# A change to a kernel

A Trainium2 kernel in raw Bass. Each change is traced through the code before it is run; then its result is given, and at the end why.

## The inputs

From the reference program:

~~~python
D_MODEL = 1024
BATCH = 1
SEQ = 256
DEPTH = 2
N_HEADS = 16
HEAD_DIM = D_MODEL // N_HEADS
D_FF = 4 * D_MODEL
N_A_LAYERS = DEPTH // 2
N_B_LAYERS = DEPTH - N_A_LAYERS
MOBA_BLOCK = 256
MOBA_TOPK = 3
MOBA_Q_CHUNK = 16
FOX_Q_BLOCK = 128
RMS_EPS = 1e-6
NEG_INF = -1e30
DEPTH_2 = 1
EXPAND = 2
D_MIX = EXPAND * D_MODEL
D_SSD = D_MIX // 2
D_MLA = D_MIX - D_SSD
SSD_HEAD_DIM = 64
SSD_HEADS = D_SSD // SSD_HEAD_DIM
SSD_GROUPS = 2
SSD_HPG = SSD_HEADS // SSD_GROUPS
SSD_STATE = 128
CONV_WIDTH = 4
CHUNK = 128
MLA_HEADS = 8
QK_NOPE = 64
QK_ROPE = 32
QK_DIM = QK_NOPE + QK_ROPE
V_HEAD = D_MLA // MLA_HEADS
Q_LORA = 384
KV_LORA = 256
ROPE_THETA = 10000.0
Q_BLOCK = 128
D_FF_2 = 2816
N_MOD = 9
EPS = 1e-6
D_CONV = D_SSD + 2 * SSD_GROUPS * SSD_STATE
IN_WIDTHS = (D_SSD, D_SSD, SSD_GROUPS * SSD_STATE, SSD_GROUPS * SSD_STATE,
             SSD_HEADS, Q_LORA, KV_LORA, QK_ROPE)
D_IN_PROJ = sum(IN_WIDTHS)
IN_SPLITS = tuple(int(v) for v in np.cumsum(IN_WIDTHS)[:-1])
def setup_inputs(seed=0):
    out = dict(first_inputs(seed))
    for name, value in second_inputs(seed + 1).items():
        if name != "x":
            out[name + "_2"] = value
    return out
def setup_inputs(seed=0):
    import zlib
    import numpy as np
    out = dict(_drawn_inputs(seed))
    spreads = {}
    factors = {'attn_norm': 8.0,
     'kv_norm': 8.0,
     'mlp_norm': 3.275,
     'final_norm': 2.708,
     'conv_b_2': 7.442,
     'd_skip_2': 7.442,
     'ssd_norm_w_2': 3.302,
     'q_norm_w_2': 8.0,
     'kv_norm_w_2': 3.142,
     'mla_norm_w_2': 3.257,
     'norm_ffn2_2': 3.438}
    for name, (base, spread) in spreads.items():
        noise = np.random.default_rng([zlib.crc32(name.encode()), seed]).standard_normal(out[name].shape)
        drawn = base * np.exp(spread * noise) if base else spread * noise
        out[name] = __import__('jax').numpy.asarray(drawn.astype(out[name].dtype))
    for name, factor in factors.items():
        out[name] = (out[name] * factor).astype(out[name].dtype)
    return out
~~~

## The kernel

This version passes the check below. Parts that the changes do not touch are left out, as marked.

~~~python
from contextlib import ExitStack
import numpy as np
import concourse.bass as bass
from concourse import mybir
ALU = mybir.AluOpType
ACT = mybir.ActivationFunctionType
AX_X = mybir.AxisListType.X
F32 = mybir.dt.float32
F32R = mybir.dt.float32r
I32 = mybir.dt.int32
U32 = mybir.dt.uint32
P = 128
S = 256
TT = S // P
D = 1024
CT = D // P
H = 16
DH = D // H
# ... lines 19 to 29 left out
SEG = S + P
Z0, XBC0, TAIL0 = 0, D, 2560
TAILW = 16 + QL + KVL + ROPE
DT0, CQ0, CKV0, KR0 = 0, 16, 16 + QL, 16 + QL + KVL
# ... lines 34 to 48 stand in the diff
U_TAIL = U_FFN1 + N_FFN
U_Z = U_TAIL + 4
U_UQ = U_Z + 4
U_UKV = U_UQ + 2
U_XBC = U_UKV + 2
U_OUT = U_XBC + 6
U_FFN2 = U_OUT + 8
U_END = U_FFN2 + N_FFN
# ... lines 57 to 59 left out
MLP_BODY = 3
FFN_BODY = 2
STAGES = ["attn0", "o0", "mlp0", "kv", "q", "o1", "mlp1", "ffn1", "mix", "lat", "mla", "ssd", "ffn2"]
PAIRS = {s: 3 if s == "lat" else 4 for s in STAGES}
PAIR0 = {s: sum(PAIRS[r] for r in STAGES[:i]) for i, s in enumerate(STAGES)}
# ... lines 65 to 68 left out
TBANK = [4, 6, 5, 7]
ROWS_A = [("attn_norm", 16), ("mlp_norm", 16), ("kv_norm", 8), ("norm_ffn1_2", 8), ("norm_mix_2", 8),
          ("norm_ffn2_2", 8), ("ssd_norm_w_2", 8), ("mla_norm_w_2", 8), ("q_norm_w_2", 3), ("kv_norm_w_2", 2),
          ("c_2", 8), ("conv_b_2", 12)]
ROWS_B = [("b_ada_2", 72), ("conv_w_2", 48)]
COL_A = {n: sum(k for _, k in ROWS_A[:i]) for i, (n, _) in enumerate(ROWS_A)}
COL_B = {n: sum(k for _, k in ROWS_B[:i]) for i, (n, _) in enumerate(ROWS_B)}
NA = sum(k for _, k in ROWS_A)
NB = sum(k for _, k in ROWS_B)
# ... lines 78 to 81 left out
def build(nc, t_in, out):
    g = t_in
    with ExitStack() as ctx:
# ... lines 85 to 89 left out
        whi = sb("whi", [P, RING, UNIT], F32R)
        wlo = sb("wlo", [P, RING, UNIT], F32R)
        x = sb("x", [P, TT, D])
        xn = sb("xn", [P, TT, D])
        ah = sb("ah", [P, CT, S], F32R)
        al = sb("al", [P, CT, S], F32R)
        bh = sb("bh", [P, CT, S], F32R)
        bl = sb("bl", [P, CT, S], F32R)
        hh = sb("hh", [P, MLP_BODY, 2, S], F32R)
        hl = sb("hl", [P, MLP_BODY, 2, S], F32R)
# ... lines 100 to 103 left out
        ident = sb("ident", [P, P])
# ... lines 105 to 107 left out
        cum = sb("cum", [P, S])
        vA = sb("vA", [P, NA])
        vB = sb("vB", [P, NB])
# ... lines 111 to 125 left out
        sm = sb("sm", [P, 8, TT * H])
        rowh = sb("rowh", [P, S], F32R)
        rowl = sb("rowl", [P, S], F32R)
        rowf = sb("rowf", [P, S])
        trig = sb("trig", [P, 4, 2 * TT * 16])
        posi = sb("posi", [P, TT], I32)
        ps = ctx.enter_context(nc.psum_tensor("ps", [P, 8, 512], F32))
# ... lines 133 to 139 left out
        qx = st[:, 0:4096].rearrange("p (h n) -> p h n", h=H)
        vt = st[:, 4096:6144].rearrange("p (t n) -> p t n", t=TT)
        kx = st[:, 6144:10240].rearrange("p (h n) -> p h n", h=H)
        aslot = st[:, 6144:6144 + ADA_RING * D].rearrange("p (b n) -> p b n", b=ADA_RING)
        aacc = st[:, 6144 + ADA_RING * D:6144 + (ADA_RING + 1) * D]
        rows = aacc.rearrange("p (j n) -> p j n", j=CT)
# ... lines 146 to 161 left out
        rB = gB[:, 0:S]
        rdiag = wflat[:, 1024:1024 + S].rearrange("p (t n) -> p t n", t=TT)
# ... lines 164 to 172 left out
        w_used = sem("w_used")
# ... lines 174 to 177 left out
        rrow_ps = sem("rrow_ps")
# ... lines 179 to 182 left out
        rows_T = sem("rows_T")
        vecs = sem("vecs")
# ... lines 185 to 190 left out
        in_hi = sem("in_hi")
        in_ready = sem("in_ready")
        dstep = sem("dstep")
        astep = sem("astep")
        pstep = sem("pstep")
        qk_copied = sem("qk_copied")
        tok_copied = sem("tok_copied")
        scored = sem("scored")
        krow_done = sem("krow_done")
# ... lines 200 to 205 left out
        f_copied = sem("f_copied")
        maxed = sem("maxed")
        exped = sem("exped")
# ... lines 209 to 225 left out
        f_done = sem("f_done")
# ... lines 227 to 230 left out
        lf_done = sem("lf_done")
        crow_ps = sem("crow_ps")
# ... lines 233 to 237 left out
        tok_copied2 = sem("tok_copied2")
# ... lines 239 to 276 left out
        qkv = tiles(g["moba_w_qkv"][0])
        foxq = tiles(g["fox_w_q"][0])
        wo = [tiles(g["w_o"][l]) for l in range(2)]
        wkv = tiles(g["w_kv"])
# ... lines 281 to 288 left out
        def slot(n):
            return n % RING
        def w_view(buf, s, kn, n):
            return buf[:, s, 0:kn * n].rearrange("p (c n) -> p c n", c=kn)
        def bank(b, n=512):
# ... lines 294 to 310 stand in the diff
            return dst[0:DH, 4 * quad + 1:4 * quad + 4:2]
        def unit_size(n):
            if U_TAIL <= n < U_Z:
                return 2 * TAILW
            if U_UQ <= n < U_XBC:
                return 768 if n == U_UQ + 1 else 2 * 768
# ... lines 317 to 319 left out
        def _(sp):
            for t in range(TT):
                sp.dma_start(x[:, t], g["x"][0, t * P:(t + 1) * P, :]).then_inc(x_landed, 16)
            def load(n, s, src, land=None):
# ... lines 324 to 326 left out
                sp.dma_start(w_view(raw, s, kn, w), src).then_inc(w_landed[s], 16)
            def a_units(n0, w, col0, count):
                for u in range(count):
                    load(n0 + u, slot(n0 + u), w[:, :, col0 + u * AW:col0 + (u + 1) * AW])
            def d_units(n0, w, k0, count, cols):
                for u in range(count):
                    load(n0 + u, slot(n0 + u), w[:, k0 + 2 * u:k0 + 2 * u + 2, cols])
# ... lines 334 to 356 left out
            def ffn_step(n0, k, i, j):
                gate_w, up_w, down_w = ffn[k]
                n = n0 + 2 + 3 * j
                col = i * (FFN_BODY * AW) + (j + 1) * AW
# ... lines 361 to 374 stand in the diff
            d_units(U_TAIL, win, 0, 4, slice(TAIL0, TAIL0 + TAILW))
            d_units(U_Z, win, 0, 4, slice(Z0, Z0 + D))
            load(U_UQ, slot(U_UQ), uq[:, 0:2, :])
            load(U_UQ + 1, slot(U_UQ + 1), uq[:, 2:3, :])
# ... lines 379 to 391 left out
        def _(pool):
            G = nc.gpsimd
            n = [0]
            def link(ins):
                n[0] += 1
                ins.then_inc(pstep, 1)
                pool.wait_ge(pstep, n[0])
# ... lines 399 to 402 left out
            G.tensor_copy(identr[:], ident[:]).then_inc(ident_done, 1)
# ... lines 404 to 419 left out
            for h in range(H):
                slope = float(np.float32(2.0 ** (-8.0 * (h + 1) / H)))
                G.tensor_scalar(kx[one, h], kx[one, h], slope * DH ** 0.5, None, ALU.mult).then_inc(krow_done, 1)
# ... lines 423 to 440 left out
        def _(act):
            A = nc.scalar
            done = [0]
            def split(n, s, size=UNIT):
                act.wait_ge(w_landed[s], landed(n, s))
                if not isinstance(n, int) or n >= RING:
                    act.wait_ge(w_used, used(n))
                A.activation(whi[:, s, 0:size], raw[:, s, 0:size], ACT.Copy).then_inc(w_hi, 1)
# ... lines 449 to 458 left out
            def splits(upto):
                while done[0] <= upto:
                    split(done[0], slot(done[0]), unit_size(done[0]))
                    done[0] += 1
# ... lines 463 to 469 left out
            def gained(stage_name, dst, gain, shift=None, npairs=4, bank_of=TBANK, ntiles=CT, first=0):
                for j in range(first, npairs):
                    act.wait_ge(tr_done, TR0[stage_name] + j + 1)
                    if stage_name == "q":
                        act.wait_ge(in_ready, PAIR0["kv"] + j + 1)
# ... lines 475 to 482 left out
                    ins.then_inc(in_hi, 1)
            def scale_rows(idx):
                act.wait_ge(r_ready, idx + 1)
                A.activation(xn[:, 1], x[:, 1], ACT.Copy, scale=newt[:, 2, 1:2]).then_inc(xn1_done, 1)
            def gate_copy(k, factor):
                act.wait_ge(gate_ps, k + 1)
                A.activation(gB[:, 0:512], bank(5), ACT.Copy, scale=factor)
# ... lines 490 to 497 stand in the diff
                    act.wait_ge(p_tr, hg - 1)
                b = h % 2
                A.activation(pb[:, b, 0:P], src(b)[:, 0:P], ACT.Exp, bias=nmx[:, b, 0:1], scale=scale,
                             accum_out=rs[:, 0, h:h + 1])
                A.activation(pb[:, b, P:SEG], src(b)[:, P:SEG], ACT.Exp, bias=nmx[:, b, 1:2], scale=scale,
                             accum_out=rs[:, 1, h:h + 1]).then_inc(exped, 1)
            def p_copy(hg, h):
                act.wait_ge(p_tr, hg + 1)
                if h >= 2:
                    act.wait_ge(pv_done, hg - 1)
                A.activation(pt[:, h % 2], bank(2 + h % 2, SEG), ACT.Copy).then_inc(p_copied, 1)
            def heads(h0, count, src, scale):
                for h in range(count):
                    head_exp(h0 + h, h, src, scale)
# ... lines 512 to 526 stand in the diff
                A.activation(dst, banks(b0, dst.shape[1]), ACT.Copy, scale=newt[:, 2, 0:1]).then_inc(tok_copied, 1)
            def chunk(cs, used_units, b, silu, buf):
                cs1 = cs + 1
                act.wait_ge(w_used, used_units)
# ... lines 531 to 533 left out
                if silu:
                    A.activation(hr, bank(b), ACT.Silu).then_inc(gated, 1)
                    act.wait_ge(h_sq, cs1)
                    A.activation(hh[:, buf].rearrange("p c n -> p (c n)"), hs, ACT.Copy).then_inc(h_hi, 1)
                else:
                    A.activation(hr, bank(b), ACT.Relu).then_inc(gated, 1)
                    act.wait_ge(gated, cs1)
                    A.activation(hh[:, buf].rearrange("p c n -> p (c n)"), hr, ACT.Square).then_inc(h_hi, 1)
# ... lines 542 to 567 left out
            col = lambda tab, cols, name, off=0: (lambda c: tab[:, cols[name] + off + c:cols[name] + off + c + 1])
            def load_rows(tbl, names, row0):
                for name, k in names:
# ... lines 571 to 575 left out
                    act.dma_start(rows[row0[name]:row0[name] + k, tbl, :], src).then_inc(landed_, 16)
# ... lines 577 to 582 left out
            act.wait_ge(vecs, 1)
# ... lines 584 to 596 left out
            act.dma_start(nB[:], bass.AP(g["final_norm"].tensor, 0, [[0, P], [1, D]])).then_inc(nb_landed, 16)
            splits(6)
            act.wait_ge(vecs, 2)
# ... lines 600 to 626 stand in the diff
            mlp(U_MLP1, CHUNK0["mlp1"])
            splits(U_FFN1 + 1)
            square(4)
# ... lines 630 to 641 left out
            act.wait_ge(w_used, TOK_END[2])
            A.activation(tail[:, 0], banks(0, TAILW), ACT.Copy).then_inc(tail_act, 1)
# ... lines 644 to 651 left out
            A.activation(sm[:, 2], sm[:, 1], ACT.Exp).then_inc(sp_exp, 1)
            A.activation(aexp[:], hb[:, 2], ACT.Exp).then_inc(al_exp, 1)
            act.wait_ge(sp_one, 2)
            A.activation(sm[:, 4], sm[:, 3], ACT.Ln).then_inc(sp_ln, 1)
# ... lines 656 to 658 left out
            for t in range(TT):
                act.wait_ge(w_used, TOK_END[3])
# ... lines 661 to 665 left out
            act.wait_ge(w_used, U_UKV)
            A.activation(qtok[:, 0], banks(4, 768), ACT.Copy).then_inc(mq_tok, 1)
            for half in range(2):
                act.wait_ge(w_used, U_UKV + 1 + half)
# ... lines 670 to 672 left out
                A.activation(vm[:, 0].rearrange("p (h n) -> p h n", h=HM)[:, 4 * half:4 * half + 4],
                             src[:, :, NOPE:192], ACT.Copy).then_inc(mq_tok, 1)
            splits(U_XBC + 1)
            for u in range(6):
# ... lines 677 to 679 left out
                for q in range(2):
                    c = 2 * u + q
                    ins = A.activation(conv_buf(u)[:, q], ps[:, u % 3, q * S:(q + 1) * S], ACT.Identity,
                                       scale=conv_w(3, c), bias=vA[:, COL_A["conv_b_2"] + c:COL_A["conv_b_2"] + c + 1])
# ... lines 684 to 686 left out
                dst = xsT[:, 2 * u:2 * u + 2] if u < 4 else bc[:, 2 * (u - 4):2 * (u - 4) + 2]
# ... lines 688 to 727 left out
        def _(dve):
# ... lines 729 to 731 left out
            def link(ins):
                n[0] += 1
                ins.then_inc(dstep, 1)
                dve.wait_ge(dstep, n[0])
            def split(u, s, size=UNIT):
# ... lines 737 to 740 left out
                V.tensor_tensor(wlo[:, s, 0:size], raw[:, s, 0:size], whi[:, s, 0:size].bitcast(F32),
                                ALU.subtract).then_inc(w_lo, 1)
            def splits(upto):
                while done[0] <= upto:
                    split(done[0], slot(done[0]), unit_size(done[0]))
                    done[0] += 1
# ... lines 747 to 763 left out
            def norm_row(j, k):
                dve.wait_ge(sq_done, 2 * j + 2)
                r = rstd(2, D, r_ready)
# ... lines 767 to 775 stand in the diff
                V.tensor_scalar(xn[:, 0], x[:, 0], r[:, 0:1], None, ALU.mult).then_inc(xn_done, 1)
            def flat(a):
                return a.rearrange("p c n -> p (c n)")
            def gained(stage_name, hi, lo, gain, shift=None, npairs=4, bank_of=TBANK, ntiles=CT, first=0):
                for j in range(first, npairs):
                    dve.wait_ge(in_hi, PAIR0[stage_name] + j + 1)
                    for q in range(min(2, ntiles - 2 * j)):
# ... lines 783 to 787 left out
                        else:
                            if j >= 2 and q == 0:
                                dve.wait_ge(in_ready, PAIR0[stage_name] + j - 1)
                            ins = V.tensor_scalar(tmp2[:, j % 2, q * S:(q + 1) * S], src, gain(c), shift(c),
                                                  ALU.mult, ALU.add)
                    if shift is not None:
                        link(ins)
                        ins = V.tensor_tensor(flat(lo[:, 2 * j:2 * j + 2]), tmp2[:, j % 2],
                                              flat(hi[:, 2 * j:2 * j + 2]).bitcast(F32), ALU.subtract)
# ... lines 797 to 806 stand in the diff
                ins.then_inc(qk_copied, 1)
            def tok_copy(idx, b0, dst):
                dve.wait_ge(w_used, TOK_END[idx])
                V.tensor_scalar(dst, banks(b0 + 2, dst.shape[1]), newt[:, 2, 1:2], None, ALU.mult).then_inc(tok_copied2, 1)
            def head_max(hg, h, src, scale):
                b = h % 2
                V.reduce_max(mx[:, b, 0:1], src[:, 0:P], AX_X)
                link(V.reduce_max(mx[:, b, 1:2], src[:, P:SEG], AX_X))
                if h >= 2:
                    dve.wait_ge(exped, hg - 1)
                V.tensor_scalar(nmx[:, b], mx[:, b], -scale, None, ALU.mult).then_inc(maxed, 1)
            def o_half(hg, count, half):
                dve.wait_ge(exped, hg)
                hs_ = slice(half * count // 2, (half + 1) * count // 2)
                link(V.reciprocal(rinv[:, :, hs_], rs[:, :, hs_]))
                dve.wait_ge(pv_done, hg)
                w = D // count
                for t in range(TT):
                    V.tensor_tensor(xn[:, t, half * 512:half * 512 + 512].rearrange("p (h n) -> p h n", n=w),
# ... lines 826 to 833 stand in the diff
                    w = pb[:, h % 2]
# ... lines 835 to 849 stand in the diff
                    head_max(h0 + h, h, bank(h % 2, SEG), scale)
                    if h == count // 2 + 2:
                        o_half(h0 + count // 2, count, 0)
                o_half(h0 + count, count, 1)
            def residual_wait(idx, t):
                if t == 0:
                    dve.wait_ge(half_done, idx + 1)
                else:
                    dve.wait_ge(w_used, RES_END[idx])
            def residual(idx):
                for t in range(TT):
                    residual_wait(idx, t)
                    for v, done_ in ((0, x_half), (1, x_ready)):
                        xv = x[:, t, v * 512:v * 512 + 512]
                        V.tensor_tensor(xv, xv, bank(2 * t + v), ALU.add).then_inc(done_, 1)
# ... lines 865 to 886 left out
            def chunk(cs, b, silu, buf):
# ... lines 888 to 890 left out
                if silu:
                    V.tensor_tensor(hs, hr, bank(b + 1), ALU.mult).then_inc(h_sq, 1)
# ... lines 893 to 941 left out
            def ada_out(b0, count):
                w0 = COL_B["b_ada_2"] + CT * b0
                dve.wait_ge(a_red, b0 + count)
                V.tensor_tensor(modT[:].rearrange("p k n -> p (k n)")[:, CT * b0:CT * (b0 + count)],
                                     ps[:, 7, CT * b0:CT * (b0 + count)], vB[:, w0:w0 + CT * count], ALU.add).then_inc(a_out, 1)
# ... lines 947 to 958 left out
            def log1p(k):
                dve.wait_ge(sp_exp, k)
                V.tensor_scalar(sm[:, 3], sm[:, 2], 1.0, None, ALU.add).then_inc(sp_one, 1)
# ... lines 962 to 967 left out
            def rows_lo(k):
                dve.wait_ge(crow_hi, k)
                V.tensor_tensor(rowl[0:H], rowf[0:H], rowh[0:H].bitcast(F32), ALU.subtract).then_inc(crow_done, 1)
# ... lines 971 to 974 left out
            na = COL_A["mlp_norm"]
            dve.wait_ge(rows_T, 1)
            V.tensor_copy(vA[:, 0:na], bank(1, na)).then_inc(vecs, 1)
            dve.wait_ge(vecs, 1)
            gained("attn0", ah, al, gcol("attn_norm"), npairs=2)
            splits(0)
            gained("attn0", ah, al, gcol("attn_norm"), first=2)
# ... lines 982 to 1037 stand in the diff
            norm_sq(3, 1)
            mlp(U_MLP1, CHUNK0["mlp1"], ADA0, ADA1)
            for k, normw in enumerate(("norm_ffn1_2", "norm_mix_2", "norm_ffn2_2")):
                modulation(k, normw)
            gate_diag(0)
            splits(U_FFN1 + 1)
# ... lines 1044 to 1081 left out
            dve.wait_ge(w_used, TOK_END[2])
# ... lines 1083 to 1214 left out
        def _(pe):
            T = nc.tensor
            def unit_wait(n):
                if isinstance(n, int):
                    pe.wait_ge(w_lo, n + 1)
                else:
                    pe.wait_ge(w_lo, n[1] * 6 + (n[0] + 1))
            def a_unit(n, s, b, xh, xl, stage_name=None):
                unit_wait(n)
                wh, wl = w_view(whi, s, CT, AW), w_view(wlo, s, CT, AW)
                for m in range(AW // P):
                    o = ps[:, b, m * S:(m + 1) * S]
                    for c in range(CT):
                        if stage_name and m == 0 and c % 2 == 0:
                            pe.wait_ge(in_ready, PAIR0[stage_name] + c // 2 + 1)
                        wmh, wml = wh[:, c, m * P:(m + 1) * P], wl[:, c, m * P:(m + 1) * P]
                        T.matmul(o, wmh, xh[:, c], start=(c == 0), stop=False)
# ... lines 1232 to 1237 stand in the diff
                for t in range(TT):
                    tt = slice(t * P, (t + 1) * P)
                    for k in range(2):
                        for a_, w_, end in ((xh, wh, False), (xh, wl, False), (xl, wh, k == 1)):
# ... lines 1242 to 1244 left out
                    ins.then_inc(half_done if t == 0 else w_used, 1)
            def d_unit(n, s, b0, kn, width, xh, xl, c0, first, last, stage_name=None):
                unit_wait(n)
                wh, wl = w_view(whi, s, kn, width), w_view(wlo, s, kn, width)
                for k in range(kn):
                    c = c0 + k
                    if stage_name and c % 2 == 0:
                        pe.wait_ge(in_ready, PAIR0[stage_name] + c // 2 + 1)
                    for t in range(TT):
                        tt = slice(t * P, (t + 1) * P)
                        outs = [(ps[:, b0 + 2 * t + v // 512, 0:min(512, width - v)], v, min(v + 512, width))
                                for v in range(0, width, 512)]
                        for o, v, e in outs:
                            T.matmul(o, xh[:, c, tt], wh[:, k, v:e], start=(first and k == 0), stop=False)
                        for o, v, e in outs:
                            T.matmul(o, xh[:, c, tt], wl[:, k, v:e], start=False, stop=False)
                        for o, v, e in outs:
                            ins = T.matmul(o, xl[:, c, tt], wh[:, k, v:e], start=False, stop=(last and k == kn - 1))
                ins.then_inc(w_used, 1)
            def d_units(n0, count, b0, xh, xl, stage_name=None, width=D, start=True):
                for u in range(count):
                    d_unit(n0 + u, slot(n0 + u), b0, 2, width, xh, xl, 2 * u, start and u == 0, u == count - 1,
                           stage_name)
            def transposes(src, ready, bank_of=TBANK, ntiles=CT, before=None):
                for t in range(TT):
                    if isinstance(ready[t], tuple):
                        pe.wait_ge(*ready[t])
                    for c in range(ntiles):
# ... lines 1273 to 1276 left out
                        o = ps[:, bank_of[c // 2], (c % 2) * S + t * P:(c % 2) * S + (t + 1) * P]
                        ins = T.transpose(o, src[:, t, c * P:(c + 1) * P], ident[:])
                        if t == TT - 1 and (c % 2 == 1 or c == ntiles - 1):
                            ins.then_inc(tr_done, 1)
# ... lines 1281 to 1289 stand in the diff
                transposes(xn, [(xn_done, n), (xn1_done, n)], before=before)
            def heads(h0, count, score, vals, w):
                def weights_T(h):
                    pe.wait_ge(exped, h0 + h + 1)
                    if h >= 2:
                        pe.wait_ge(p_copied, h0 + h - 1)
                    for k in range(3):
                        ins = T.transpose(ps[:, 2 + h % 2, k * P:(k + 1) * P], pb[:, h % 2, k * P:(k + 1) * P], ident[:])
                    ins.then_inc(p_tr, 1)
                def values(h):
                    pe.wait_ge(p_copied, h0 + h + 1)
# ... lines 1301 to 1306 left out
                    T.matmul(ps[:, 6 + half, cols], pth[:, S:SEG], v[1], start=False, stop=True).then_inc(pv_done, 1)
                for h in range(2):
                    score(h).then_inc(scored, 1)
                for h in range(count):
                    weights_T(h)
                    if h + 2 < count:
                        score(h + 2).then_inc(scored, 1)
# ... lines 1314 to 1341 stand in the diff
            def pair_score(h):
                o = bank(h % 2, SEG)
                q, k = qx[0:DH + 1, h], kx[0:DH + 1, h]
                T.matmul(o[:, 0:P], q[:, 0:P], k[:, 0:P], start=True, stop=False)
                T.matmul(o[:, 0:P], identr[:], maskq[:], start=False, stop=True)
                T.matmul(o[:, P:SEG], q[:, P:S], k, start=True, stop=False)
                return T.matmul(o[:, S:SEG], identr[:], maskq[:], start=False, stop=True)
# ... lines 1349 to 1361 left out
            def gate_rows(k, b):
                pe.wait_ge(diag_done, k + 1)
                for q in range(2):
                    ins = T.matmul(bank(b[q]), cum[:, P:S],
                                   diag[:, 4 * q:4 * q + 4].rearrange("p c n -> p (c n)"), start=True, stop=True)
# ... lines 1367 to 1373 stand in the diff
                def up_(n, s, cs, b, name=None):
                    if not isinstance(cs, int) or cs - c0 >= MLP_BODY:
                        pe.wait_ge(gated, cs - (MLP_BODY - 1))
                    a_unit(n, s, b, ah, al, name)
# ... lines 1378 to 1397 left out
            def swiglu(n0, c0, stage_name):
# ... lines 1399 to 1416 left out
                last_d_unit(n0 + N_FFN - 1, slot(n0 + N_FFN - 1), hh[:, 0], hl[:, 0], 0)
            pe.wait_ge(ident_done, 1)
            pe.wait_ge(gain_landed, 16)
# ... lines 1420 to 1442 stand in the diff
            raw_T(2, {6: (a_out, 1)})
            pe.wait_ge(wf_done, 1)
            for c in range(CT):
                if c % 2 == 0:
                    pe.wait_ge(in_ready, PAIR0["kv"] + c // 2 + 1)
                o = ps[0:H, 3, 0:S]
                T.matmul(o, wfh[:, c], ah[:, c], start=(c == 0), stop=False)
# ... lines 1450 to 1480 stand in the diff
            gate_rows(0, (5, 7))
            norm_T(5, {4: (gate_done, 1)})
            swiglu(U_FFN1, CHUNK0["ffn1"], "ffn1")
            norm_T(6)
            d_units(U_TAIL, 4, 0, ah, al, "mix", width=TAILW)
# ... lines 1486 to 1490 left out
            pe.wait_ge(in_ready, PAIR0["lat"] + 3)
# ... lines 1492 to 1599 left out
~~~

## The check

Each version is built for the chip and then run in the instruction-level simulator with its race detector on. The run must end, and the outputs must be finite and agree with the reference within bounds. A version can fail by a data race, a semaphore race, a deadlock, NaN or inf, wrong values, a read of memory that it has not written, or a refusal by the build. The simulator fills memory that was never written with NaN and refuses most reads of bytes that still belong to an earlier tile.

## Change 1, to the kernel above

~~~diff
--- before.py
+++ after.py
@@ -34,15 +34,16 @@
 UNIT = 2048
 AW = UNIT // CT
 RING = 3
-U_QK = 0
-U_V = U_QK + 2 * D // AW
-U_WO0 = U_V + 4
+U_ATT0 = 0
+U_V = 3
+U_WO0 = U_ATT0 + 12
 U_MLP0 = U_WO0 + 4
+QK_POS = [0, 1, 2, 7, 8, 9, 10, 11]
+QK_BANK = [0, 1, 2, 6, 7, 6, 7, 6]
+WOVEN = 10
 N_MLP = 2 * F1 // AW
-U_K = U_MLP0 + N_MLP
-U_VS = U_K + D // AW
-U_Q = U_VS + 4
-U_WO1 = U_Q + D // AW
+U_ATT1 = U_MLP0 + N_MLP
+U_WO1 = U_ATT1 + 12
 U_MLP1 = U_WO1 + 4
 U_FFN1 = U_MLP1 + N_MLP
 N_FFN = 3 * F2 // AW
@@ -294,17 +295,14 @@
             return ps[:, b, 0:n]
         def banks(b, n):
             return ps[:].rearrange("p b n -> p (b n)")[:, 512 * b:512 * b + n]
-        QK_UNITS = [*range(U_QK, U_V), *range(U_K, U_VS), *range(U_Q, U_WO1)]
-        TOK_END = [U_WO0, U_Q, U_Z, U_UQ]
-        RES_END = [U_MLP0, U_K, U_MLP1, U_FFN1, U_TAIL, U_FFN2, U_END]
+        TOK_END = [U_ATT0 + U_V + 4, U_ATT1 + U_V + 4, U_Z, U_UQ]
+        RES_END = [U_MLP0, U_ATT1, U_MLP1, U_FFN1, U_TAIL, U_FFN2, U_END]
         def up_end(n0, i, j, per, body):
             first = n0 + (1 if per == 2 else 2)
             later = n0 + per * j + (0 if per == 2 else 1)
             return (first if j == 0 else later) if isinstance(i, int) else i * (per * body) + later
-        def qk_bank(m):
-            return 4 + m % 3 if m < 8 else m % 2
         def qk_half(m, odd):
-            return ps[DH * odd:DH * odd + DH, qk_bank(m)].rearrange("p (c n) -> p c n", c=2)
+            return ps[DH * odd:DH * odd + DH, QK_BANK[m]].rearrange("p (c n) -> p c n", c=2)
         def even_heads(dst, quad):
             return dst[0:DH, 4 * quad:4 * quad + 3:2]
         def odd_heads(dst, quad):
@@ -361,14 +359,16 @@
                 load(i * (3 * FFN_BODY) + (n), slot(n), gate_w[:, :, bass.ds(col, AW)])
                 load(i * (3 * FFN_BODY) + (n + 1), slot(n + 1), up_w[:, :, bass.ds(col, AW)])
                 load(i * (3 * FFN_BODY) + (n + 2), slot(n + 2), down_w[:, bass.ds(i * (2 * FFN_BODY) + 2 * j, 2), :])
-            a_units(U_QK, qkv, 0, 3)
-            a_units(U_QK + 3, qkv, 3 * AW, 5)
-            d_units(U_V, qkv, 0, 4, slice(2 * D, 3 * D))
+            def attention(n0, wq, wk, k0, wv, v0):
+                for m, u in enumerate(QK_POS):
+                    if u == U_V + 4:
+                        d_units(n0 + U_V, wv, 0, 4, slice(v0, v0 + D))
+                    w, col = (wq, 0) if m % 2 else (wk, k0)
+                    a_units(n0 + u, w, col + (m // 2) * AW, 1)
+            attention(U_ATT0, qkv, qkv, D, qkv, 2 * D)
             d_units(U_WO0, wo[0], 0, 4, slice(0, D))
             mlp(U_MLP0, 0)
-            a_units(U_K, wkv, 0, 4)
-            d_units(U_VS, wkv, 0, 4, slice(D, 2 * D))
-            a_units(U_Q, foxq, 0, 4)
+            attention(U_ATT1, foxq, wkv, 0, wkv, D)
             d_units(U_WO1, wo[1], 0, 4, slice(0, D))
             mlp(U_MLP1, 1)
             swiglu(U_FFN1, 0)
@@ -490,8 +490,7 @@
                 A.activation(gB[:, 512:D], bank(7), ACT.Copy, scale=factor).then_inc(gate_done, 1)
             def plain(h0, j, dst):
                 act.wait_ge(pv_done, h0 + 4 * (j + 1))
-                A.activation(dst[:, 2 * j:2 * j + 2].rearrange("p c n -> p (c n)"), bank(TBANK[j]),
-                             ACT.Copy).then_inc(in_hi, 1)
+                A.activation(dst.rearrange("p c n -> p (c n)"), bank(4 + j % 2), ACT.Copy).then_inc(in_hi, 1)
             def head_exp(hg, h, src, scale):
                 act.wait_ge(maxed, hg + 1)
                 if h >= 2:
@@ -512,15 +511,22 @@
                     if h:
                         p_copy(h0 + h - 1, h - 1)
                 p_copy(h0 + count - 1, count - 1)
-            def block_heads(h0):
+            def block_heads(n0, h0, att):
+                def p_exp(h):
+                    head_exp(h0 + h, h, lambda b: bank(b, SEG), DH ** -0.5)
+                splits(n0 + U_V + 5)
+                p_exp(0)
+                p_exp(1)
+                tok_copy(att, 4, vt[:, 0])
                 for h in range(H):
-                    head_exp(h0 + h, h, lambda b: bank(b, SEG), DH ** -0.5)
-                    if h:
-                        p_copy(h0 + h - 1, h - 1)
-                    if h >= 6 and h % 4 == 2:
-                        plain(h0, h // 4 - 1, ah)
-                p_copy(h0 + H - 1, H - 1)
-                plain(h0, 3, ah)
+                    p_copy(h0 + h, h)
+                    if h % 2 == 0 and h <= WOVEN:
+                        splits(n0 + U_V + 6 + h // 2)
+                    if h + 2 < H:
+                        p_exp(h + 2)
+                    if h >= 5 and h % 4 == 1:
+                        plain(h0, h // 4 - 1, hh[:, h // 4 - 1])
+                plain(h0, 3, ah[:, 6:8])
             def tok_copy(idx, b0, dst):
                 act.wait_ge(w_used, TOK_END[idx])
                 act.wait_ge(r_ready, idx + 1)
@@ -600,27 +606,21 @@
             A.activation(cact[:], vA[:, COL_A["c_2"]:COL_A["c_2"] + CT], ACT.Silu).then_inc(cact_done, 1)
             act.wait_ge(small_landed, 16 * (5 + TT))
             A.activation(wfh[:], wf[:], ACT.Copy).then_inc(wf_hi, 1)
-            splits(U_WO0 + 1)
-            tok_copy(0, 0, vt[:, 0])
-            splits(U_WO0 + 2)
-            block_heads(0)
+            block_heads(U_ATT0, 0, 0)
             splits(U_MLP0 + 1)
             gained("mlp0", ah, col(vA, COL_A, "mlp_norm"))
             square(1)
             mlp(U_MLP0, 0)
-            splits(U_K + 1)
+            splits(U_ATT1 + 1)
             gained("kv", ah, col(vA, COL_A, "kv_norm"))
             square(2)
             gained("q", bh, col(vA, COL_A, "attn_norm", CT))
-            splits(U_K + 3)
+            splits(U_ATT1 + 3)
             act.wait_ge(sp_in, 1)
             A.activation(sm[:, 2], sm[:, 1], ACT.Exp).then_inc(sp_exp, 1)
             act.wait_ge(sp_one, 1)
             A.activation(sm[:, 4], sm[:, 3], ACT.Ln).then_inc(sp_ln, 1)
-            splits(U_Q + 1)
-            tok_copy(1, 4, vt[:, 0])
-            splits(U_WO1 + 2)
-            block_heads(H)
+            block_heads(U_ATT1, H, 1)
             splits(U_MLP1 + 1)
             gained("mlp1", ah, col(vA, COL_A, "mlp_norm", CT))
             square(3)
@@ -767,9 +767,9 @@
                 for t in range(TT):
                     ins = V.tensor_scalar(rdiag[:, t], ident[:], r[:, t:t + 1], None, ALU.mult)
                 ins.then_inc(rdiag_done, 1)
-            def r_row(k, b):
+            def r_row(k):
                 dve.wait_ge(rrow_ps, k + 1)
-                link(V.tensor_copy(rB, bank(b, S)))
+                link(V.tensor_copy(rB, ps[:, 3, S:2 * S]))
             def norm(j):
                 dve.wait_ge(sq_done, 2 * j + 2)
                 r = rstd(2, D, r_ready)
@@ -797,10 +797,10 @@
                     ins.then_inc(in_ready, 1)
             def plain(stage_name, j, hi, lo):
                 dve.wait_ge(in_hi, PAIR0[stage_name] + j + 1)
-                V.tensor_tensor(flat(lo[:, 2 * j:2 * j + 2]), bank(TBANK[j]),
-                                flat(hi[:, 2 * j:2 * j + 2]).bitcast(F32), ALU.subtract).then_inc(in_ready, 1)
-            def qk_copy(m, dst, quad):
-                dve.wait_ge(w_used, QK_UNITS[m] + 1)
+                V.tensor_tensor(flat(lo), bank(4 + j % 2), flat(hi).bitcast(F32), ALU.subtract).then_inc(in_ready, 1)
+            def qk_copy(n0, m):
+                dve.wait_ge(w_used, n0 + QK_POS[m] + 1)
+                dst, quad = (qx if m % 2 else kx), m // 2
                 for odd, heads_ in ((0, even_heads), (1, odd_heads)):
                     r = rB[DH * odd:DH * odd + DH].unsqueeze(1).to_broadcast([DH, 2, S])
                     ins = V.tensor_tensor(heads_(dst, quad), qk_half(m, odd), r, ALU.mult)
@@ -826,8 +826,11 @@
                                     bank(4 + 2 * t + half).rearrange("p (h n) -> p h n", n=w),
                                     rinv[:, t, hs_].unsqueeze(2).to_broadcast([P, count // 2, w]),
                                     ALU.mult).then_inc(o_ready, 1)
-            def block_heads(h0, stage_name):
+            def block_heads(n0, h0, att, stage_name):
                 scale = DH ** -0.5
+                def p_max(h):
+                    dve.wait_ge(scored, h0 + h + 1)
+                    head_max(h0 + h, h, bank(h % 2, SEG), scale)
                 def normalise(h):
                     dve.wait_ge(exped, h0 + h + 1)
                     link(V.reciprocal(rinv[:, :, h:h + 1], rs[:, :, h:h + 1]))
@@ -835,15 +838,25 @@
                     V.tensor_scalar(w[:, 0:P], w[:, 0:P], rinv[:, 0, h:h + 1], None, ALU.mult)
                     V.tensor_scalar(w[:, P:SEG], w[:, P:SEG], rinv[:, 1, h:h + 1], None,
                                     ALU.mult).then_inc(p_normed, 1)
+                splits(n0 + U_V + 5)
+                p_max(0)
+                p_max(1)
+                normalise(0)
+                tok_copy(att, 4, vt[:, 1])
                 for h in range(H):
-                    dve.wait_ge(scored, h0 + h + 1)
-                    head_max(h0 + h, h, bank(h % 2, SEG), scale)
-                    if h:
-                        normalise(h - 1)
-                    if h >= 7 and h % 4 == 3:
-                        plain(stage_name, h // 4 - 1, ah, al)
-                normalise(H - 1)
-                plain(stage_name, 3, ah, al)
+                    if h < WOVEN:
+                        normalise(h + 1)
+                    if h % 2 == 0 and h <= WOVEN:
+                        splits(n0 + U_V + 6 + h // 2)
+                    if h % 2 == 1 and h < WOVEN:
+                        qk_copy(n0, 3 + h // 2)
+                    if h + 2 < H:
+                        p_max(h + 2)
+                    if WOVEN <= h < H - 1:
+                        normalise(h + 1)
+                    if h >= 5 and h % 4 == 1:
+                        plain(stage_name, h // 4 - 1, hh[:, h // 4 - 1], hl[:, h // 4 - 1])
+                plain(stage_name, 3, ah[:, 6:8], al[:, 6:8])
             def heads(h0, count, scale):
                 for h in range(count):
                     dve.wait_ge(scored, h0 + h + 1)
@@ -982,56 +995,49 @@
             splits(2)
             dve.wait_ge(ident_done, 1)
             norm_row(0, 0)
-            r_row(0, 7)
-            qk_copy(0, qx, 0)
+            r_row(0)
+            qk_copy(U_ATT0, 0)
             splits(3)
             dve.wait_ge(rows_T, 2)
-            V.tensor_copy(vA[:, na:NA], ps[:, 0, na:NA])
-            V.tensor_copy(vB[:], ps[:, 0, P:P + NB]).then_inc(vecs, 1)
+            V.tensor_copy(vA[:, na:NA], ps[:, 4, na:NA])
+            V.tensor_copy(vB[:], ps[:, 4, P:P + NB]).then_inc(vecs, 1)
             dve.wait_ge(vecs, 2)
-            for m in range(1, 8):
-                qk_copy(m, qx if m < 4 else kx, m % 4)
-                splits(m + 3)
+            qk_copy(U_ATT0, 1)
+            splits(4)
+            qk_copy(U_ATT0, 2)
+            splits(6)
             dve.wait_ge(wf_hi, 1)
             V.tensor_tensor(wfl[:], wf[:], wfh[:].bitcast(F32), ALU.subtract).then_inc(wf_done, 1)
-            splits(U_WO0 + 1)
-            tok_copy(0, 0, vt[:, 1])
-            splits(U_WO0 + 2)
             dve.wait_ge(const, 1)
-            block_heads(0, "o0")
+            block_heads(U_ATT0, 0, 0, "o0")
             splits(U_MLP0 + 1)
             residual(0)
             gained("mlp0", ah, al, gcol("mlp_norm"))
             norm_sq(1, 0)
             mlp(U_MLP0, 0, 0, ADA0)
-            splits(U_K + 1)
+            splits(U_ATT1 + 1)
             scaled_residual_halves(1, 0)
             gained("kv", ah, al, gcol("kv_norm"))
             norm_row(2, 1)
             gained("q", bh, bl, gcol("attn_norm", CT))
-            splits(U_K + 2)
-            r_row(1, 2)
+            splits(U_ATT1 + 2)
+            r_row(1)
             dve.wait_ge(f_ps, 1)
             V.tensor_tensor(rowf[0:H], ps[0:H, 3, 0:S], rB[0:H], ALU.mult).then_inc(f_copied, 1)
-            qk_copy(8, kx, 0)
-            splits(U_K + 3)
+            qk_copy(U_ATT1, 0)
+            splits(U_ATT1 + 3)
             dve.wait_ge(f_done, 1)
             link(V.tensor_tensor(by_t(sm[:, 0]), by_t(bank(3, TT * H)), hb[:, 0:1].to_broadcast([P, TT, H]), ALU.add))
             V.scalar_tensor_tensor(sm[:, 1], sm[:, 0], -1.0, sm[:, 0], ALU.mult, ALU.min).then_inc(sp_in, 1)
             log1p(1)
             V.scalar_tensor_tensor(sm[:, 5], sm[:, 0], 0.0, sm[:, 4], ALU.min, ALU.subtract).then_inc(lf_done, 1)
-            for m in range(1, 4):
-                qk_copy(8 + m, kx, m)
-                splits(U_K + m + 3)
+            for m in range(1, 3):
+                qk_copy(U_ATT1, m)
+                splits(U_ATT1 + m + 3)
+            splits(U_ATT1 + 6)
             dve.wait_ge(crow_ps, 1)
             V.tensor_scalar(rowf[0:H], ps[0:H, 3, 0:S], -(DH ** 0.5), None, ALU.mult).then_inc(row_f, 1)
-            splits(U_Q + 1)
-            tok_copy(1, 4, vt[:, 1])
-            for m in range(4):
-                splits(U_Q + m + 2)
-                qk_copy(12 + m, qx, m)
-            splits(U_WO1 + 2)
-            block_heads(H, "o1")
+            block_heads(U_ATT1, H, 1, "o1")
             splits(U_MLP1 + 1)
             residual(2)
             gained("mlp1", ah, al, gcol("mlp_norm", CT))
@@ -1232,6 +1238,17 @@
                         T.matmul(o, wmh, xl[:, c], start=False, stop=False)
                         ins = T.matmul(o, wml, xh[:, c], start=False, stop=(c == CT - 1))
                 ins.then_inc(w_used, 1)
+            def half_unit(n, s, b, xh, xl, m, stage_name=None):
+                unit_wait(n)
+                wh, wl = w_view(whi, s, CT, AW), w_view(wlo, s, CT, AW)
+                o = ps[:, b, m * S:(m + 1) * S]
+                for c in range(CT):
+                    wmh, wml = wh[:, c, m * P:(m + 1) * P], wl[:, c, m * P:(m + 1) * P]
+                    T.matmul(o, wmh, xh[:, c], start=(c == 0), stop=False)
+                    T.matmul(o, wmh, xl[:, c], start=False, stop=False)
+                    ins = T.matmul(o, wml, xh[:, c], start=False, stop=(c == CT - 1))
+                if m == AW // P - 1:
+                    ins.then_inc(w_used, 1)
             def last_d_unit(n, s, xh, xl, c0):
                 unit_wait(n)
                 wh, wl = w_view(whi, s, 2, D), w_view(wlo, s, 2, D)
@@ -1281,9 +1298,9 @@
             def raw_T(j, before=None):
                 transposes(x, [{0: (x_half, TT * (j - 1) + t + 1), 4: (x_ready, 2 * (j - 1) + t + 1)}
                                for t in range(TT)], before=before)
-            def r_rows(k, b):
+            def r_rows(k):
                 pe.wait_ge(rdiag_done, k + 1)
-                T.matmul(bank(b, S), cum[:, P:S], rdiag.rearrange("p t n -> p (t n)"), start=True,
+                T.matmul(ps[:, 3, S:2 * S], cum[:, P:S], rdiag.rearrange("p t n -> p (t n)"), start=True,
                          stop=True).then_inc(rrow_ps, 1)
             def norm_T(j, before=None):
                 n = {5: 1, 6: 2, 7: 3}[j]
@@ -1314,28 +1331,54 @@
                     if h:
                         values(h - 1)
                 values(count - 1)
-            def block_heads(h0, score, bank_free):
+            def block_heads(n0, h0, att, stage_name, qh, ql):
+                def score(h):
+                    if h >= 2:
+                        pe.wait_ge(exped, h0 + h - 1)
+                    if h % 4 == 0:
+                        pe.wait_ge(qk_copied, 8 * att + h // 2 + 2)
+                    pair_score(h).then_inc(scored, 1)
                 def weights_T(h):
                     pe.wait_ge(p_normed, h0 + h + 1)
                     if h >= 2:
                         pe.wait_ge(p_copied, h0 + h - 1)
+                    elif h == 0:
+                        pe.wait_ge(qk_copied, 8 * att + 3)
                     for k in range(3):
                         ins = T.transpose(ps[:, 2 + h % 2, k * P:(k + 1) * P], pb[:, h % 2, k * P:(k + 1) * P], ident[:])
                     ins.then_inc(p_tr, 1)
                 def values(h):
                     pe.wait_ge(p_copied, h0 + h + 1)
-                    c, r = h // 2, slice(DH * (h % 2), DH * (h % 2) + DH)
-                    o = ps[r, TBANK[c // 2], (c % 2) * S:(c % 2) * S + S]
+                    if h >= 8 and h % 4 == 0:
+                        pe.wait_ge(in_ready, PAIR0[stage_name] + h // 4 - 1)
+                    r = slice(DH * (h % 2), DH * (h % 2) + DH)
+                    c = (h % 4) // 2
+                    o = ps[r, 4 + (h // 4) % 2, c * S:(c + 1) * S]
                     pth, v = pt[:, h % 2], [vt[:, t, h * DH:(h + 1) * DH] for t in range(TT)]
                     T.matmul(o, v[0], pth[:, 0:S], start=True, stop=False)
                     T.matmul(o[:, P:S], v[1], pth[:, S:SEG], start=False, stop=True).then_inc(pv_done, 1)
-                for h in range(2):
-                    score(h).then_inc(scored, 1)
+                def fill(h):
+                    m = 3 + h // 2
+                    if h == 0:
+                        pe.wait_ge(tok_copied, att + 1)
+                        pe.wait_ge(tok_copied2, att + 1)
+                    if m >= 5 and h % 2 == 0:
+                        pe.wait_ge(qk_copied, 8 * att + m - 1)
+                    n = n0 + QK_POS[m]
+                    xh, xl = (qh, ql) if m % 2 else (ah, al)
+                    half_unit(n, slot(n), QK_BANK[m], xh, xl, h % 2)
+                score(0)
+                score(1)
+                d_unit(n0 + U_V + 3, slot(n0 + U_V + 3), 4, 2, D, ah, al, 6, False, True)
                 for h in range(H):
-                    if h + 2 < H:
-                        pe.wait_ge(bank_free, h0 + h + 1)
-                        score(h + 2).then_inc(scored, 1)
-                    weights_T(h)
+                    if h < WOVEN:
+                        weights_T(h)
+                        fill(h)
+                        score(h + 2)
+                    else:
+                        if h + 2 < H:
+                            score(h + 2)
+                        weights_T(h)
                     if h:
                         values(h - 1)
                 values(H - 1)
@@ -1367,7 +1410,8 @@
                 ins.then_inc(gate_ps, 1)
             def wo_units(n0, stage_name):
                 for u in range(3):
-                    d_unit(n0 + u, slot(n0 + u), 0, 2, D, ah, al, 2 * u, u == 0, False, stage_name)
+                    pe.wait_ge(in_ready, PAIR0[stage_name] + u + 1)
+                    d_unit(n0 + u, slot(n0 + u), 0, 2, D, hh[:, u], hl[:, u], 0, u == 0, False)
                 pe.wait_ge(in_ready, PAIR0[stage_name] + 4)
                 last_d_unit(n0 + 3, slot(n0 + 3), ah, al, 6)
             def mlp(n0, c0, stage_name, b0, nb):
@@ -1420,23 +1464,19 @@
             na = COL_A["mlp_norm"]
             T.transpose(ps[:, 1, 0:na], rows[0:na, 0, :], ident[0:na, 0:na]).then_inc(rows_T, 1)
             transposes(x, [(x_landed, 16 * TT)] * TT)
-            for m in range(8):
+            for m in range(3):
                 if m == 2:
                     pe.wait_ge(const, 1)
-                    r_rows(0, 7)
+                    r_rows(0)
                     pe.wait_ge(rows_landed, 16 * (len(ROWS_A) + len(ROWS_B) - 1))
-                    T.transpose(ps[:, 0, 0:NA], rows[0:NA, 0, :], ident[0:NA, 0:NA])
-                    T.transpose(ps[:, 0, P:P + NB], rows[0:NB, 1, :], ident[0:NB, 0:NB]).then_inc(rows_T, 1)
-                if m >= 3:
-                    pe.wait_ge(qk_copied, m - 2)
-                a_unit(U_QK + m, slot(U_QK + m), qk_bank(m), ah, al, "attn0" if m == 0 else None)
+                    T.transpose(ps[:, 4, 0:NA], rows[0:NA, 0, :], ident[0:NA, 0:NA])
+                    T.transpose(ps[:, 4, P:P + NB], rows[0:NB, 1, :], ident[0:NB, 0:NB]).then_inc(rows_T, 1)
+                a_unit(U_ATT0 + m, slot(U_ATT0 + m), QK_BANK[m], ah, al, "attn0" if m == 0 else None)
             pe.wait_ge(vecs, 2)
-            d_units(U_V, 4, 0, ah, al)
-            pe.wait_ge(qk_copied, 8)
-            pe.wait_ge(tok_copied, 1)
-            pe.wait_ge(tok_copied2, 1)
+            for u in range(3):
+                d_unit(U_ATT0 + U_V + u, slot(U_ATT0 + U_V + u), 4, 2, D, ah, al, 2 * u, u == 0, False)
             pe.wait_ge(krow_done, H)
-            block_heads(0, pair_score, exped)
+            block_heads(U_ATT0, 0, 0, "o0", ah, al)
             wo_units(U_WO0, "o0")
             raw_T(1)
             mlp(U_MLP0, 0, "mlp0", 0, ADA0)
@@ -1450,31 +1490,23 @@
                 T.matmul(o, wfh[:, c], al[:, c], start=False, stop=False)
                 ins = T.matmul(o, wfl[:, c], ah[:, c], start=False, stop=(c == CT - 1))
             ins.then_inc(f_ps, 1)
-            for m in range(8, 12):
-                if m > 9:
-                    pe.wait_ge(qk_copied, m - 1)
-                a_unit(U_K + m - 8, slot(U_K + m - 8), qk_bank(m), ah, al)
-                if m == 8:
-                    r_rows(1, 2)
-                if m == 9:
-                    pe.wait_ge(f_copied, 1)
-                    for t in range(TT):
-                        ins = T.transpose(ps[:, 3, t * H:(t + 1) * H], rowf[0:H, t * P:(t + 1) * P], ident[0:H, 0:H])
-                    ins.then_inc(f_done, 1)
-            pe.wait_ge(lf_done, 1)
-            lf = sm[:, 5].rearrange("p (t h) -> p t h", t=TT)
-            T.matmul(ps[0:H, 3, 0:S], lf[:, 0], cum[:], start=True, stop=False)
-            T.matmul(ps[0:H, 3, P:S], lf[:, 1], cum[:, 0:P], start=False, stop=True).then_inc(crow_ps, 1)
-            pe.wait_ge(in_ready, PAIR0["q"] + 4)
-            d_units(U_VS, 4, 4, ah, al)
-            for m in range(12, 16):
-                pe.wait_ge(qk_copied, m - 1)
-                a_unit(U_Q + m - 12, slot(U_Q + m - 12), qk_bank(m), bh, bl)
-            pe.wait_ge(qk_copied, 16)
-            pe.wait_ge(tok_copied, 2)
-            pe.wait_ge(tok_copied2, 2)
+            a_unit(U_ATT1, slot(U_ATT1), QK_BANK[0], ah, al)
+            r_rows(1)
+            a_unit(U_ATT1 + 1, slot(U_ATT1 + 1), QK_BANK[1], bh, bl, "q")
+            pe.wait_ge(f_copied, 1)
+            for t in range(TT):
+                ins = T.transpose(ps[:, 3, t * H:(t + 1) * H], rowf[0:H, t * P:(t + 1) * P], ident[0:H, 0:H])
+            ins.then_inc(f_done, 1)
+            a_unit(U_ATT1 + 2, slot(U_ATT1 + 2), QK_BANK[2], ah, al)
+            for u in range(3):
+                if u == 2:
+                    pe.wait_ge(lf_done, 1)
+                    lf = sm[:, 5].rearrange("p (t h) -> p t h", t=TT)
+                    T.matmul(ps[0:H, 3, 0:S], lf[:, 0], cum[:], start=True, stop=False)
+                    T.matmul(ps[0:H, 3, P:S], lf[:, 1], cum[:, 0:P], start=False, stop=True).then_inc(crow_ps, 1)
+                d_unit(U_ATT1 + U_V + u, slot(U_ATT1 + U_V + u), 4, 2, D, ah, al, 2 * u, u == 0, False)
             pe.wait_ge(krow_landed, 16)
-            block_heads(H, pair_score, exped)
+            block_heads(U_ATT1, H, 1, "o1", bh, bl)
             wo_units(U_WO1, "o1")
             raw_T(3)
             mlp(U_MLP1, CHUNK0["mlp1"], "mlp1", ADA0, ADA1)
~~~

### Trace

1. Hunks in order.
- Constants: `U_ATT0=0`, `U_V=3`, `U_WO0=12`, `QK_POS`, `QK_BANK`, `WOVEN=10`; V units sit at offsets 3 to 6, QK units at 0,1,2,7..11.
- `TOK_END` = 7 and `U_ATT1+7`; `qk_half` uses `QK_BANK`.
- SP `attention`: new load order, even m is K, odd m is Q.
- ACT `plain`: bank `4 + j%2`, into `hh[:, j]` or `ah[:, 6:8]`.
- ACT `block_heads` and main: splits and `tok_copy(att, 4, …)` woven in.
- DVE `r_row` reads `ps[:, 3, S:2S]`; `plain`, `qk_copy`, `block_heads`, main rewritten; `vA`/`vB` read from bank 4.
- PE `half_unit`, `r_rows` into bank 3, `block_heads` with `fill`, `wo_units` from `hh`/`hl`, both attention preambles.

2. Unit order. SP: m=0,1,2 load units 0,1,2; at u=7 `d_units` loads 3..6, then 7..11. PE consumes 0,1,2,3,4,5, 6 in `block_heads`, 7..11 in `fill`. `w_used` rises once per unit (second half only, `AW//P-1 = 1`), so `w_used >= n+1` still means unit n is done. `kx` quad `m//2` takes `k0 + (m//2)*AW`, `qx` column `(m//2)*AW`; layer 1 feeds odd m from `bh`, `bl`. Indices agree.

3. Liveness of the weave, att=0. Split n needs unit n−3 used (ring of 3; `used` is left out). ACT `splits(8)` needs unit 5, issued before `score(0)`, which needs `qk_copied >= 2`, given by DVE before its `block_heads`. `tok_copy` needs `w_used >= 7`, from the `d_unit` after `score(1)`. h=0: `splits(9)` needs unit 6. h=2: `splits(10)` needs unit 7, finished by `fill(1)`, which follows `weights_T(1)` and `normalise(1)` (DVE trip 0). DVE trip 1: `normalise(2)` needs `p_exp(2)` (ACT trip 0), then `qk_copy(3)` waits `w_used >= 8`. `score(4)` (PE trip 2) waits `qk_copied >= 4`: m=0..3. `score(8)` waits 6 (m=5, DVE trip 5, unit 9 from `fill(5)`); `score(12)` waits 8 (m=7, trip 9). h=10: `splits(14)` needs unit 11. `values(8)` waits `in_ready >= PAIR0+1`, from `plain(0)` at trip 5, which needs `pv_done >= 4`. No cycle appears.

4. Banks 6/7. V occupies banks 4..7. `fill(0)` waits on `tok_copied` and `tok_copied2`, covering banks 6,7 and, by PE order, `values(0)` into bank 4. m=5 into bank 6 waits `qk_copied >= 4` (m=3 read); m=6 waits 5; m=7 waits 6. These waits close the reuse.

5. Banks 0,1,2. `score(0)`/`score(1)` overwrite banks 0,1 after `qk_copied >= 2`. `weights_T(0)` writes bank 2 after `qk_copied >= 3`. `weights_T(1)` writes bank 3 after `p_normed`, later on DVE than `r_row` and the `rowf` read. `score(h+2)` waits `exped >= h+1`, which follows `maxed`. Ordered.

6. Banks 4/5 for outputs. Quads 0,2 use bank 4, quads 1,3 bank 5. `values(8)` waits DVE `plain(0)`, itself after ACT's via `in_hi`; `values(12)` waits `PAIR0+2`. ACT `plain(0)` reads bank 4 while `values(4..7)` write bank 5. `hh` has `MLP_BODY=3` buffers of `[2, S]`, j=0..2 fit, and `d_unit(..., hh[:, u], hl[:, u], 0, …)` indexes c=0,1. `plain(3)` writes `ah[:, 6:8]` after `pv_done >= 16`, past all fills. Layer 1 writes `hh` after `pv_done`, which follows the MLP matmuls on PE; the Trainium skill, "PSUM — Partial Sum Buffer", states that matmuls complete in program order.

7. Layer 0 preamble, bank 4. Question: do the rows transposes overwrite bank 4 while `gained("attn0")` reads it? `TBANK[0]=4`; unit 0 waited `in_ready` up to pair 4 before them. V units wait `vecs >= 2`. Closed by those two lines.

8. Layer 0, banks 0 and 1. Unit 1 writes bank 1, earlier read by `tensor_copy(vA…, bank(1, na))`, which precedes `gained` on DVE with `dve.wait_ge(vecs, 1)`; `in_ready` carries it.

9. Layer 1 preamble, bank 3. PE writes the forget logits to `ps[0:H, 3, 0:S]`, raises `f_ps`, runs unit 0, then `r_rows(1)` writes `ps[:, 3, S:2S]` with `start=True`. That clears written-bits only; the forget group is finished and its data stays. DVE: `r_row(1)` waits `rrow_ps >= 2`, then reads the logits, so neither read overlaps the `r_rows` write. The next PE write to bank 3 waits `f_copied`, raised after the linked `r_row`. The `cum` matmuls wait `lf_done`, after DVE's read of `bank(3, TT*H)`. They open a group in bank 3 while V groups are open in banks 4..7, a different zero region.

10. Layer 1, banks 0,1,2 and 4..7 at entry. Question: can unit 0 write bank 0 while residual reads are pending? The forget matmuls wait `in_ready` for "kv", after `scaled_residual_halves`. Banks 4..7 are read by `gained("q")`; unit 1 with stage name "q" waits up to `PAIR0["q"]+4` before any V unit, replacing the removed wait. Does `r_rows(1)` block it? It needs `norm_row(2,1)`, ahead of `gained("q")` on DVE.

11. Layer 1 liveness. `d_unit` u=0 (unit +3) needs DVE `splits(+3)`, before `f_done` wait: given. u=1 needs +4, after `lf_done` and `qk_copy(1)`. ACT splits +4 only in `block_heads`, after its Exp/Ln, which need only `sp_in`, `sp_one`. DVE `splits(+6)` needs unit 3 used, then waits `crow_ps`, issued by PE after u=1. The `krow_landed` DMA follows `row_f`; its lines are left out.

12. Aliasing. `aslot` and `aacc`/`rows` overlay `kx` (`st` 6144..10240). `rows = aacc` begins at `6144 + ADA_RING*D`; `ADA_RING` is left out. Before, DVE first wrote `kx` at m=4, after `vecs >= 2`. Now `qk_copy(U_ATT0, 0)` writes `kx` quad 0, heads 0..3, `st` 6144..7168, before `dve.wait_ge(rows_T, 2)`. For any `ADA_RING >= 1` `rows` starts at 7168 or later, so no overlap; quad 1 (m=2) comes after `rows_T >= 2`. In layer 1, m=0 is `kx` quad 0 at the same position as before. Whether `aslot` loads for the second MLP wait on a count such as `scored` is left out.

13. Same-engine neighbours. DVE `normalise(h+1)` rewrites `pb[(h+1)%2]` after `exped`; ACT `p_exp(h+2)` waits `p_tr >= hg-1` before overwriting `pb`. `rB` written under `link`, read by `qk_copy` up to trip 9; `rB` lies in `gB`, whose next printed writer is `r_row(1)` or `gate_copy`, far later. `pt` reuse keeps the `pv_done` wait. `values(0)` reads `vt` after both `tok_copied` waits in `fill(0)`. `tok_copy` reads `newt[:, 2]` now later, still before `norm_sq(1,0)`. `wf_done` only moves earlier.

14. ACT early order in layer 0: `splits(6)` precedes `vecs >= 2`; unit 3 use needs `vecs >= 2`, raised by DVE after `splits(3)` and `rows_T >= 2`, which need units 0,1 and the row DMAs issued earlier. `splits(6)` therefore completes.

15. Weighing. No cycle or unordered access shows in the printed lines. The riskiest new access is the reuse of bank 4 by `values(8)`, closed by `pe.wait_ge(in_ready, PAIR0[stage_name] + h // 4 - 1)`, with the shared bank 3 next, closed by `f_copied`. Residual risk lies in omitted lines (`rdiag` in `wflat`, `aslot`, `hh` neighbours). The forecast is a pass.

Verdict before the run: it passes the check (chance of passing: 66 in 100).

### Result

The version passed the check. It also gave the right result on a Trainium2 chip.

## Why change 1 passed

A near version failed with a data race:

~~~text
PsumBankConflict: PSUM bank conflict (core 0): DVE READ(ps) and the earlier PE WRITE(ps) both use PSUM bank 3, partitions 0-31, and nothing orders them: the earlier instruction is PE instruction #116 and engine DVE is only synchronized with PE instructions through #114.
Prior Instruction I-4069 :  PE Matmult out=[dt.float32@ps_set+1664:[[4096, 128], [1, 120]]] in=[dt.float32@ident_set:[[128, 120], [1, 120]], dt.float32@stage_set+10368:[[11264, 120], [1, 128]]] start_tensor_calc=True stop_tensor_calc=True is_transpose=True tile_size=(128, 128) tile_position=(0, 0)  update:S[rows_T]++1
[cut]
~~~

From that version to this one:

~~~diff
--- before.py
+++ after.py
@@ -1000,6 +1000,6 @@
             splits(3)
             dve.wait_ge(rows_T, 2)
-            V.tensor_copy(vA[:, na:NA], ps[:, 3, na:NA])
-            V.tensor_copy(vB[:], ps[:, 3, P:P + NB]).then_inc(vecs, 1)
+            V.tensor_copy(vA[:, na:NA], ps[:, 4, na:NA])
+            V.tensor_copy(vB[:], ps[:, 4, P:P + NB]).then_inc(vecs, 1)
             dve.wait_ge(vecs, 2)
             qk_copy(U_ATT0, 1)
@@ -1470,11 +1470,11 @@
                     r_rows(0)
                     pe.wait_ge(rows_landed, 16 * (len(ROWS_A) + len(ROWS_B) - 1))
-                    T.transpose(ps[:, 3, 0:NA], rows[0:NA, 0, :], ident[0:NA, 0:NA])
-                    T.transpose(ps[:, 3, P:P + NB], rows[0:NB, 1, :], ident[0:NB, 0:NB]).then_inc(rows_T, 1)
+                    T.transpose(ps[:, 4, 0:NA], rows[0:NA, 0, :], ident[0:NA, 0:NA])
+                    T.transpose(ps[:, 4, P:P + NB], rows[0:NB, 1, :], ident[0:NB, 0:NB]).then_inc(rows_T, 1)
                 a_unit(U_ATT0 + m, slot(U_ATT0 + m), QK_BANK[m], ah, al, "attn0" if m == 0 else None)
+            pe.wait_ge(vecs, 2)
             for u in range(3):
                 d_unit(U_ATT0 + U_V + u, slot(U_ATT0 + U_V + u), 4, 2, D, ah, al, 2 * u, u == 0, False)
             pe.wait_ge(krow_done, H)
-            pe.wait_ge(vecs, 2)
             block_heads(U_ATT0, 0, 0, "o0", ah, al)
             wo_units(U_WO0, "o0")
~~~

The weak place is bank 3 in the layer 0 preamble. The change moves `r_rows` to `ps[:, 3, S:2 * S]`, and DVE's `r_row(0)` reads it after waiting only on `rrow_ps`. The two `rows` transposes follow on PE at once, with no wait on DVE. In the near version they wrote `ps[:, 3, 0:NA]` and `ps[:, 3, P:P + NB]`. The message names the transpose that updates `rows_T` (120 columns at offset 1664 = 3·512 + 128, PE #116) and a DVE read synchronized only through #114, two places earlier, where the `r_rows(0)` matmul stands; the only printed DVE read of bank 3 there that is not behind `dve.wait_ge(rows_T, 2)` is the `r_row(0)` copy. The columns are disjoint (128 to 247 against 256 to 511). The rule, from the message and from the Trainium skill, "PSUM — Partial Sum Buffer", is that two engines collide per bank and 32-partition quadrant, whatever the columns.

This version sends the transposes to bank 4. Its earlier readers, `gained("attn0")`, are covered by unit 0's `in_ready` waits. DVE reads bank 4 after `dve.wait_ge(rows_T, 2)`. The V units now write banks 4 to 7, so `pe.wait_ge(vecs, 2)` stands before the `d_unit` loop; bank 4 with that wait left after the loop would likely race (not run). Bank 3's next write, `weights_T(1)`, waits on `p_normed`.

The trace in hindsight. Two side remarks were false, neither touching the verdict. Step 12 has `aacc`/`rows` overlay `kx`, but the message reads `rows[0:NB, 1, :]` at offset 10368 = 10240 + 128, so `rows` starts at 10240, where `kx` ends. Step 13 says `tok_copy` reads `newt[:, 2]` later, but its `w_used` wait fell from 12 to 7 in layer 0. Step 7 decided it: the transposes in bank 4 and `vecs >= 2` before the V units are the lines that differ from the failing version, and unit 0's `in_ready` waits, the same in both, cover the earlier readers of bank 4. Step 5 closed layer 0's later write to bank 3 and step 9 closed layer 1, but no step asked what PE writes to bank 3 straight after `r_rows(0)`, the spot where the near version broke; step 15 ranked `values(8)` as riskiest instead. Steps 3, 11, 12 and 14 rested on left-out lines (`used`, the `krow_landed` DMA, `ADA_RING`, `aslot`). The pass settles these and step 15's doubts on `rdiag` and `hh` for this run.

To carry over. When a change moves a PSUM result into spare columns of a bank, list every PE write to that bank between the producer's increment and the reader's completion: two engines on disjoint columns in one bank and quadrant still need to be ordered, as by a semaphore. When a scratch result moves to another bank, check that the wait for its readers stands before that bank's next writer.
